# A change to a kernel

A Trainium2 kernel in raw Bass. Each change is traced through the code before it is run; then its result is given, and at the end why.

## The inputs

From the reference program:

~~~python
D_MODEL = 1024
BATCH = 1
SEQ = 256
DEPTH = 1
CHUNK = 64
Q_BLOCK = 128
HEAD_DIM = 64
D_MIX = D_MODEL
SB_HEADS = 8
SB_WIDTH = SB_HEADS * HEAD_DIM
RW_WIDTH = D_MIX - SB_WIDTH
RW_HEADS = RW_WIDTH // HEAD_DIM
DECAY_LORA = 64
AAA_LORA = 64
GATE_LORA = 128
RW_PROJ = 3 * RW_WIDTH + DECAY_LORA + AAA_LORA + GATE_LORA
PROJ_WIDTH = 3 * SB_WIDTH + RW_PROJ
D_FF = 2816
FFN_HALF = 0.5
RMS_EPS = 1e-6
LNX_EPS = 64e-5
GRID_W = 64
CTX_LEN = 256
EPS = 1e-6
N_HEADS = 8
HEAD_DIM_2 = D_MODEL // 16
QK_W = N_HEADS * 2 * HEAD_DIM_2
V_W = N_HEADS * 2 * HEAD_DIM_2
ATTN_SCALE = HEAD_DIM_2 ** -0.5
ROT_FREQS = HEAD_DIM_2 // 4
ROPE_BASE = 10000.0
LAMBDA_STD = 0.1
F_GROUPS = 4
F_GROUP_DIM = D_MODEL // 8
F_W = F_GROUPS * F_GROUP_DIM
Q_OFF = 0
K_OFF = Q_OFF + QK_W
V_OFF = K_OFF + QK_W
F_OFF = V_OFF + V_W
GA_OFF = F_OFF + F_W
GF_OFF = GA_OFF + D_MODEL
PROJ_W = GF_OFF + D_MODEL
N_GROUPS = 4
EXPERTS_PER_GROUP = 4
N_EXPERTS = N_GROUPS * EXPERTS_PER_GROUP
def setup_inputs(seed=0):
    out = dict(first_inputs(seed))
    for name, value in second_inputs(seed + 1).items():
        if name != "x":
            out[name + "_2"] = value
    return out
def setup_inputs(seed=0):
    import zlib
    import numpy as np
    out = dict(_drawn_inputs(seed))
    spreads = {}
    factors = {'sb_q_norm': 3.624,
     'sb_k_norm': 3.914,
     'rw_w2': 5.597,
     'rw_a0': 3.681,
     'rw_k_k': 4.615,
     'rw_k_a': 3.308,
     'rw_ln_w': 3.91,
     'rw_ln_b': 8.0,
     'norm_ffn2': 3.319,
     'b_mod_2': 3.524,
     'norm1_g_2': 8.0,
     'norm2_g_2': 6.545,
     'lam_q1_2': 64.0,
     'lam_k1_2': 64.0,
     'lam_q2_2': 5.192,
     'lam_k2_2': 4.702,
     'subln_g_2': 8.0,
     'b_router_group_2': 8.0,
     'b_router_expert_2': 8.0,
     'final_g_2': 8.106}
    for name, (base, spread) in spreads.items():
        noise = np.random.default_rng([zlib.crc32(name.encode()), seed]).standard_normal(out[name].shape)
        drawn = base * np.exp(spread * noise) if base else spread * noise
        out[name] = __import__('jax').numpy.asarray(drawn.astype(out[name].dtype))
    for name, factor in factors.items():
        out[name] = (out[name] * factor).astype(out[name].dtype)
    return out
~~~

## The kernel

This version passes the check below. Parts that the changes do not touch are left out, as marked.

~~~python
from contextlib import ExitStack
import numpy as np
import concourse.bass as bass
from concourse import mybir
P = 128
F32 = mybir.dt.float32
F32R = mybir.dt.float32r
U32 = mybir.dt.uint32
ACT = mybir.ActivationFunctionType
ALU = mybir.AluOpType
AX_X = mybir.AxisListType.X
T = 256
# ... lines 13 to 19 left out
NCH = T // CH
# ... lines 21 to 29 left out
HI_RING = 3
# ... lines 31 to 40 left out
def constant_table():
# ... lines 42 to 70 left out
    kn = 2 * np.pi * (np.outer(tok, tok) % T) / T
# ... lines 72 to 106 left out
MATRICES = ["x", "ffn1_gate", "ffn1_up", "ffn1_down", "w_in", "rw_w2", "rw_a2", "rw_g2", "w_out", "ffn2_gate",
            "ffn2_up", "ffn2_down", "ctx_2", "w_mod_2", "w_in_2", "w_attn_out_2", "w_four_out_2", "w_out_2",
            "w_router_group_2", "w_router_expert_2", "w_exp_gate_2", "w_exp_up_2", "w_exp_down_2"]
def build(nc, a, out):
    ctx = ExitStack()
# ... lines 112 to 130 stand in the diff
                         ("route_max", 1), ("route_diff", 1), ("chosen", 1), ("tables", 10), ("rounds", 1)],
        }
        for what, count, tags in (("ss", 2, ("n1", "n2", "n3", "ctx", "n4", "n5", "n6")),
                                  ("root", 2, ("n1", "n2", "n3", "ctx", "n4", "n5", "n6")),
# ... lines 135 to 146 left out
        for group, events in shared.items():
            count = 0
            for name, n in events:
                base[name] = (group, count)
                count += n
        def S(name):
            group = base.get(name, (name, 0))[0]
            if group not in sems:
                sems[group] = ctx.enter_context(nc.semaphore(group))
            return sems[group]
        def W(name, n):
            before = base.get(name, (name, 0))[1]
            return S(name), n + before if before else n
        def sb(name, shape):
            return ctx.enter_context(nc.sbuf_tensor(name, shape, F32))
# ... lines 162 to 171 left out
        arena, arena_r = with_r("arena", [P, 27 * 1024])
        modc = sb("modc", [P, 48])
        small = sb("small", [P, 72])
        ps = ctx.enter_context(nc.psum_tensor("ps", [P, 8, 512], F32))
# ... lines 176 to 178 left out
        def V(name, i=0):
            at, _ = VEC_AT[name]
            return vec[:, at + i:at + i + 1]
# ... lines 182 to 187 left out
        ident, ones, head_mean = C("ident"), C("ones"), C("head_mean")
# ... lines 189 to 192 left out
        def rows(n):
            return slot(n).rearrange("p (k n) -> p k n", k=2)
# ... lines 195 to 212 left out
        def last_first(last, fs):
            if last:
                return [(f, t) for t in range(TT) for f in fs]
            return [(f, t) for f in fs for t in range(TT)]
# ... lines 217 to 219 left out
        N_WIN = N_FFN1 + 3 * FFC
        N_WOUT = N_WIN + 13
        N_FFN2 = N_WOUT + 4
# ... lines 223 to 253 left out
        sig_w, cum, av, w_in_, w_inv, w_ex, g_rw = (tiles(j) for j in (6, 7, 8, 9, 10, 11, 12))
        kk, sq, kf = tiles(13), tiles(14), tiles(15)
        arz = A(16, 4096).rearrange("p (q k c j n) -> p q k c j n", q=2, k=4, c=NCH, j=2)
        b_bar, k_bar, bonus = tiles(20), tiles(21), tiles(22)
        vz = A(0, 2048).rearrange("p (q t n) -> p q t n", q=2, t=TT)
        b_tok = A(13).rearrange("p (t n) -> p t n", t=TT)
        k_tok = A(10).rearrange("p (t n) -> p t n", t=TT)
        ab_t, rb_t, ak_t, rk_t = (A(j).rearrange("p (i n) -> p i n", n=CH) for j in (6, 7, 8, 9))
        q_raw, kn = tiles(23), tiles(24)
        v_sb = A(25).rearrange("p (t n) -> p t n", t=TT)
        qz = A(4, 2048).rearrange("p (q k n) -> p q k n", q=2, k=4)
        sb_e, sb_sp, sb_att = ([A(j, 768).rearrange("p (h n) -> p h n", h=2) for j in js]
                               for js in ((23, 20), (11, 21), (15, 3)))
        mix = [tiles(26), tiles(2)]
# ... lines 268 to 272 left out
        y_rw, y_c, y_n = tiles(15), tiles(24), tiles(4)
        w_end = small[:, 0:16].rearrange("p (k c) -> p k c", k=4)
        ssum, rstd = small[:, 16:18], small[:, 18:20]
        sb_sq_q, sb_sq_k = tiles(14), tiles(3)
# ... lines 277 to 308 left out
        EPS_COL, LNX_COL = C("eps")[:, 0:1], C("eps")[:, 1:2]
        def banks(b0):
            return ps[:, b0:b0 + 2, :].rearrange("p b (f n) -> p (b f) n", f=2)
# ... lines 312 to 320 left out
        def _(sp):
            def load(n, src, it=None, per=0):
                if n >= RING:
                    sp.wait_ge(*W("w_used", at(n - RING + 1, it, per)))
# ... lines 325 to 380 left out
        def _(pool):
            def modulate(tag, places, pairs, first, vectors):
# ... lines 383 to 386 left out
                def chunk(b, it, done, load_next=True):
                    before = 2 * done + b
                    for i, (prod, o) in enumerate(vectors):
                        prod = prod[b]
                        pool.wait_ge(*W("mod_prod_" + tag, it * (2 * n) + (before * n + i + 1)))
                        pool.tensor_tensor(prod[:, 0:4, :], prod[:, 0:4, :], prod[:, 4:8, :], ALU.add).then_inc(
                            S("mod_half_" + tag), 1)
                        pool.wait_ge(*W("mod_half_" + tag, it * (4 * n) + (2 * (before * n + i) + 1)))
                        pool.tensor_tensor(prod[:, 0:2, :], prod[:, 0:2, :], prod[:, 2:4, :], ALU.add).then_inc(
                            S("mod_half_" + tag), 1)
                        pool.wait_ge(*W("mod_half_" + tag, it * (4 * n) + (2 * (before * n + i) + 2)))
                        pool.tensor_tensor(o[:, bass.ds(it * 512 + (done * 512 + b * 256), 256)], prod[:, 0, :],
                                           prod[:, 1, :], ALU.add).then_inc(S("mod_kept_" + tag), 1)
# ... lines 400 to 411 left out
            pool.wait_ge(*W("w_used", N_FFN1 + 3 * FFC))
# ... lines 413 to 417 left out
            pool.wait_ge(*W("gram_b_masked", 8))
# ... lines 419 to 432 left out
            pool.wait_ge(*W("w_used", N_FFN2))
# ... lines 434 to 439 left out
        def _(pe):
            def weight(n, it=None, per=0):
                pe.wait_ge(*W(f"w_in_slot{n % RING}", at(16 * (n // RING + 1), it, 16 * per // RING)))
            def split_weight(n, it=None, per=0):
                pe.wait_ge(*W("w_lo", at(n_split(n) + 1, it, per)))
            def mm(out_, lhsT, rhs, start=True, stop=True, group=False):
                return pe.matmul(out_, lhsT, rhs, start=start, stop=stop, skip_group_check=group)
# ... lines 447 to 462 left out
            def ffn(n0, tag):
                def half(n, bank, it, first=False):
# ... lines 465 to 472 left out
                    m.then_inc(S("w_used"), 1)
                def down(i, it=None):
# ... lines 475 to 477 left out
                    for f, t in last_first(i == FFC - 1, range(2)):
                            for h in range(2):
                                m = mm3(ps[:, 4 + 2 * t + h, :],
                                        [z[:, i % 2, f, t * P:(t + 1) * P] for z in (hid_hi, hid_lo)],
                                        [w[:, f, h * 512:(h + 1) * 512] for w in (hi_rows(n), lo_rows(n))],
                                        start=i == 0 and f == 0, stop=i == FFC - 1 and f == 1, group=True)
                            if i == FFC - 1 and (f, t) == (1, 0):
                                m.then_inc(S("tile_0"), 1)
                    m.then_inc(S("w_used"), 1)
                def chunk(i, it=None):
                    if i >= 2:
                        pe.wait_ge(*W(tag + "_silu", at(i - 1, it, 2)))
                    half(n0 + n_gate(i), 2 * (i % 2), it, i == 0)
                    if i >= 2:
                        pe.wait_ge(*W(tag + "_hidden", at(i - 1, it, 2)))
                    half(n0 + n_up(i), 2 * (i % 2) + 1, it)
# ... lines 494 to 501 left out
                    chunk(i)
                if n0 == N_FFN2:
                    pe.wait_ge(*W("mod_kept_2", 16))
                    pe.wait_ge(*W("f2_hidden", FFC))
# ... lines 506 to 522 stand in the diff
                return m
            pe.wait_ge(*W("ident_in", 16))
            norm_transposes("n1", 4)
            ffn(N_FFN1, "f1")
            pe.wait_ge(*W("mod_kept_1", 16))
# ... lines 528 to 545 left out
            def project(j, token_major=False):
                n = N_WIN + j
                weight(n)
                if j >= 4:
                    pe.wait_ge(*W("win_copied", j - 3))
                for f in range(2):
                    for k in range(KT):
                        if token_major:
                            m = mm(ps[:, j % 4, f * 256:(f + 1) * 256], h_t[:, k, f * P:(f + 1) * P],
                                   cols(n)[:, k, :], start=k == 0, stop=k == KT - 1)
                        else:
                            m = mm(ps[:, j % 4, f * T:(f + 1) * T], cols(n)[:, k, f * P:(f + 1) * P], h_t[:, k, :],
                                   start=k == 0, stop=k == KT - 1)
                m.then_inc(S("w_used"), 1)
            lora_w, lora_a, lora_g = small_w["w2"], small_w["a2"], small_w["g2"]
            def four(b0, f, sem):
                for k in range(4):
                    m = f(ps[:, b0 + k // 2, (k % 2) * T:(k % 2 + 1) * T], k)
                    if k % 2:
                        m.then_inc(S(sem), 1)
            project(0)
            project(1)
# ... lines 568 to 570 left out
            four(4, lambda o, k: mm(o, lora_w[0:64, k * P:(k + 1) * P], t_w[0:64, :]), "lora_w")
            four(6, lambda o, k: mm(o, lora_a[64:128, k * P:(k + 1) * P], x_wa[64:128, :]), "lora_a")
            project(2)
            project(3)
            pe.wait_ge(*W("sig_g", 1))
            pe.wait_ge(*W("sig_w", 4))
            four(4, lambda o, k: mm(o, lora_g[:, k * P:(k + 1) * P], s_g), "lora_g")
            project(4)
            pe.wait_ge(*W("kk_sq", 1))
            pe.wait_ge(*W("sig_a", 4))
            four(6, lambda o, k: mm(o, head_mean, sq[:, k, :]), "kk_ms")
            project(5)
            project(6)
            pe.wait_ge(*W("g_copied", 2))
            pe.wait_ge(*W("bonus_prod", 1))
# ... lines 586 to 615 stand in the diff
                        m = mm(ps[c * CH:(c + 1) * CH, b0 + h // 4, (h % 4) * P:(h % 4 + 1) * P],
                               src[:, h // 2, (2 * t + c) * CH:(2 * t + c + 1) * CH],
                               arz[:, h % 2, h // 2, 2 * t + c, :, :])
                    if h % 4 == 3:
                        m.then_inc(S(sem), 1)
            pe.wait_ge(*W("arz", 4))
            pe.wait_ge(*W("win_copied", 13))
            gram(b_bar, 0, 0, "gram_b")
# ... lines 624 to 629 stand in the diff
                g = p % 2
                if p < 2:
                    pe.wait_ge(*W("gram_b_masked", 4 * (p + 1)))
                else:
                    pe.wait_ge(*W("sb_expo", p - 1))
                for h in range(2):
                    mm(ps[:, 2 * g + h, 0:256], kn[:, p, 0:P], qz[:, h, p, :], group=True)
                    m = mm(ps[:, 2 * g + h, 256:384], kn[:, p, P:T], qz[:, h, p, P:T], start=False, group=True)
                m.then_inc(S("sb_z"), 1)
            def sb_sums(p):
                g = p % 2
                pe.wait_ge(*W("sb_sp", p + 1))
                for h in range(2):
                    sp_ = sb_sp[g][:, h, :]
                    mm(ps[:, 2 * g + h, 0:256], C("neg_tri"), sp_[:, 0:256], start=False, group=True)
                    mm(ps[:, 2 * g + h, 128:256], C("neg_ones"), sp_[:, 256:384], start=False, group=True)
                    m = mm(ps[:, 2 * g + h, 256:384], C("neg_tri"), sp_[:, 256:384], start=False, group=True)
# ... lines 647 to 699 left out
            for c in range(NCH):
# ... lines 701 to 705 left out
                for h in range(8):
                    o = ps[rows_, 0, h * CH:(h + 1) * CH]
                    if c:
                        mm(o, arz[:, h % 2, h // 2, c, 0, :], state[:, c % 2, h // 2, :], stop=False)
# ... lines 710 to 719 left out
                if c < NCH - 1:
                    for h in range(8):
                        o = ps[(h % 2) * HD:(h % 2 + 1) * HD, 4, (h // 2) * HD:(h // 2 + 1) * HD]
                        mm(o, b_tok[:, t, h * HD:(h + 1) * HD], u_z[:, c % 2, h * HD:(h + 1) * HD], stop=False)
                        m = mm(o, k_tok[:, t, h * HD:(h + 1) * HD], vz[:, c % 2, t, h * HD:(h + 1) * HD],
# ... lines 725 to 728 left out
                for h in range(8):
                    o = ps[(h % 2) * HD:(h % 2 + 1) * HD, 2 + c % 2, (h // 2) * CH:(h // 2 + 1) * CH]
                    if c:
                        mm(o, state[:, c % 2, h // 2, :], arz[:, h % 2, h // 2, c, 1, :], stop=False)
                    mm(o, u_z[:, c % 2, h * HD:(h + 1) * HD], rb_t[:, 8 * t + h, :], start=c == 0, stop=False)
# ... lines 734 to 745 stand in the diff
            pe.wait_ge(*W("mod_cols", 3))
            pe.wait_ge(*W("f2_hidden", FFC))
            norm_transposes("ctx", 0, ctx_x)
            def product(j, group, part=slice(0, 2)):
# ... lines 750 to 754 left out
                if group == "v":
# ... lines 756 to 760 left out
                else:
                    for f in range(2):
                        for k in range(KT):
                            if group == "k":
# ... lines 765 to 771 left out
                if part.stop == 2:
                    m.then_inc(S("w_used"), 1)
# ... lines 774 to 794 left out
            mm(ps[:, 1, 0:2], ones, small[:, 34:36]).then_inc(S("lam_sum"), 1)
# ... lines 796 to 843 left out
            for c in range(2):
# ... lines 845 to 851 left out
                m.then_inc(S("w_used"), 1)
            for c in range(4):
# ... lines 854 to 862 left out
                m.then_inc(S("w_used"), 1)
            for c in range(4):
# ... lines 865 to 867 left out
                for f, t in last_first(c == 3, range(2)):
# ... lines 869 to 873 left out
                        if c == 3 and (f, t) == (1, 0):
                            m.then_inc(S("tile_0"), 1)
                m.then_inc(S("w_used"), 1)
# ... lines 877 to 910 left out
            with pe.Fori(0, n_r * (E // 2)) as i:
# ... lines 912 to 921 left out
                for e in range(2):
                    for w in range(2):
                        for c in range(2):
# ... lines 925 to 930 left out
                            m.then_inc(S("w_used"), 1)
# ... lines 932 to 941 left out
                for e in range(2):
                    for c in range(2):
# ... lines 944 to 951 left out
                        m.then_inc(S("w_used"), 1)
# ... lines 953 to 957 left out
        def _(act):
            def f(out_, in_, func, **kw):
                return act.activation(out_, in_, func, **kw)
            def norm(tag):
                for t in range(TT):
# ... lines 963 to 966 left out
                    f(xn[:, t, :], x[:, t, :], ACT.Square, accum_out=ssum[:, t:t + 1]).then_inc(S(tag + "_ss"), 1)
                    act.wait_ge(*W(tag + "_ss", t + 1))
                    f(rstd[:, t:t + 1], ssum[:, t:t + 1], ACT.Sqrt, scale=1.0 / D, bias=EPS_COL).then_inc(
                        S(tag + "_root"), 1)
            def norm_cols(tag, gain, shift=None, b0=0, c=1):
                for k in range(4, 8):
                    act.wait_ge(*W(tag + "_turned", k // 2 + 1))
                    f(hall[:, c, k, :], ps[:, b0 + k // 2, (k % 2) * T:(k % 2 + 1) * T], ACT.Identity,
                      scale=gain(k), bias=shift(k) if shift else 0.0).then_inc(S(tag + "_cols_a"), 1)
# ... lines 976 to 980 left out
            def split(n, it=None, per=0):
                act.wait_ge(*W(f"w_in_slot{n % RING}", at(16 * (n // RING + 1), it, 16 * per // RING)))
                if n >= HI_RING:
                    act.wait_ge(*W("w_used", at(n - HI_RING + 1, it, per)))
                f(hi(n), slot(n), ACT.Copy).then_inc(S("w_hi"), 1)
# ... lines 986 to 997 left out
            for g in range(2):
                first = ROW_AT["b_mod_2"][0] + (2 + 3 * g) * D
                act.dma_start(gate_rows[0:1, g * D:(g + 1) * D], a["rows"][:, first:first + D]).then_inc(
                    S("gate_rows"), 16)
            def ffn(n0, tag):
                def chunk(i, it=None):
                    act.wait_ge(*W("w_used", at(n0 + n_gate(i) + 1, it, 6)))
# ... lines 1005 to 1027 left out
            def copy_out(j):
                act.wait_ge(*W("w_used", N_WIN + j + 1))
# ... lines 1030 to 1040 left out
                f(o, bank, ACT.Copy).then_inc(S("win_copied"), 1)
# ... lines 1042 to 1046 left out
            for k in range(4):
                act.wait_ge(*W("lora_w", k // 2 + 1))
                f(sig_w[:, k, :], ps[:, 4 + k // 2, (k % 2) * T:(k % 2 + 1) * T], ACT.Sigmoid,
                  bias=V("rw_w0", k)).then_inc(S("sig_w"), 1)
            for k in range(4):
                act.wait_ge(*W("lora_a", k // 2 + 1))
                f(av[:, k, :], ps[:, 6 + k // 2, (k % 2) * T:(k % 2 + 1) * T], ACT.Sigmoid,
                  bias=V("rw_a0", k)).then_inc(S("sig_a"), 1)
# ... lines 1055 to 1065 left out
            f(sq, kk, ACT.Square).then_inc(S("kk_sq"), 1)
            for h in range(2):
                act.wait_ge(*W("lora_g", h + 1))
                f(g_rw[:, 2 * h:2 * h + 2, :], ps[:, 4 + h, :].rearrange("p (f n) -> p f n", f=2),
                  ACT.Copy).then_inc(S("g_copied"), 1)
            copy_out(4)
            act.wait_ge(*W("kk_ms", 2))
            f(sq, banks(6), ACT.Sqrt, scale=float(HD)).then_inc(S("kk_norm"), 1)
            copy_out(5)
            copy_out(6)
# ... lines 1076 to 1100 stand in the diff
                act.wait_ge(*W("sb_z", p + 1))
                if p == 0:
                    act.wait_ge(*W("gram_k", 4))
                if p >= 2:
# ... lines 1105 to 1109 left out
                f(sb_e[g], sb_e[g], ACT.Ln, bias=1.0).then_inc(S("sb_ln"), 1)
# ... lines 1111 to 1120 left out
            for j in range(2):
                act.wait_ge(*W("sb_o", 2 * j + 2))
                f(sq[:, 2 * j:2 * j + 2, :], ps[:, 4 + j, :].rearrange("p (f n) -> p f n", f=2),
                  ACT.Square).then_inc(S("sbo_sq"), 1)
            act.wait_ge(*W("sbo_ms", 2))
            f(kn, banks(6), ACT.Sqrt, bias=EPS_COL).then_inc(S("sbo_root"), 1)
# ... lines 1127 to 1136 left out
            for c in range(NCH):
# ... lines 1138 to 1141 left out
                act.wait_ge(*W("rec_y", c + 1))
                f(y_rw[:, :, c * CH:(c + 1) * CH], ps[:, 2 + c % 2, 0:256].rearrange("p (k n) -> p k n", k=4),
                  ACT.Copy).then_inc(S("y_kept"), 1)
            for j in range(2):
# ... lines 1146 to 1152 stand in the diff
                split(N_FFN2 + n)
            norm("n3")
            norm_cols_hi("n3", lambda k: V("norm_ffn2", k))
            for t in range(TT):
                act.wait_ge(*W(f"ctx_in{t}", 16))
                f(A(23 + t), ctx_x[:, t, :], ACT.Square, accum_out=small[:, 22 + t:23 + t]).then_inc(S("ctx_ss"), 1)
                act.wait_ge(*W("ctx_ss", t + 1))
                f(small[:, 24 + t:25 + t], small[:, 22 + t:23 + t], ACT.Sqrt, scale=1.0 / D,
                  bias=EPS_COL).then_inc(S("ctx_root"), 1)
            ffn(N_FFN2, "f2")
# ... lines 1163 to 1168 left out
            split(N_WIN2)
# ... lines 1170 to 1172 left out
            split(N_WIN2 + 1)
            norm("n4")
            split(N_WIN2 + 2)
# ... lines 1176 to 1178 left out
            for j in range(22):
                act.wait_ge(*W("w_used", N_WIN2 + j + 1))
# ... lines 1181 to 1188 left out
                elif j < 12:
                    f(v_all[:, :, (j - 8) * 256:(j - 7) * 256], banks(b0), ACT.Copy).then_inc(S("w2_copied"), 1)
# ... lines 1191 to 1198 left out
            def attend(h):
                for t in range(TT):
# ... lines 1201 to 1204 left out
                    for i in range(2):
                        f(probs[n % 4][:, i, :], ps[:, 4 + 2 * t + i, :], ACT.Exp, scale=HD ** -0.5,
                          bias=small[:, 28 + 2 * t + i:29 + 2 * t + i],
                          accum_out=small[:, 36 + 2 * (n % 4) + i:37 + 2 * (n % 4) + i]).then_inc(S("att_p"), 1)
            def keep_head(h):
# ... lines 1210 to 1212 left out
                f(heads_sq[:, h, :], heads[:, h, :], ACT.Square).then_inc(S("heads_sq"), 1)
            attend(0)
            act.wait_ge(*W("lam_sum", 1))
            f(small[:, 32:34], ps[:, 1, 0:2], ACT.Exp).then_inc(S("lam_exp"), 1)
# ... lines 1217 to 1232 left out
            act.dma_start(row_f, a["rows"][:, 0:1044]).then_inc(S("route_in"), 16)
            split(N_FO)
            for j in range(4):
                act.wait_ge(*W("heads_ss", j + 1))
                f(heads_rms[:, 2 * j:2 * j + 2, :], halves(4 + j), ACT.Sqrt, scale=1.0 / P,
                  bias=EPS_COL).then_inc(S("heads_root"), 1)
# ... lines 1239 to 1276 left out
            with act.Fori(0, n_r * (E // 2)) as i:
                act.wait_ge(*W("gathered", i * 2 + 3))
                for k in range(4, 8):
                    f(h_sel[:, k, :], ps[:, 1, (k - 4) * P:(k - 3) * P], ACT.Identity, scale=mod(3, k),
                      bias=mod(2, k)).then_inc(S("h_sel_a"), 1)
                for e in range(2):
                    half = slice(e * SLOTS, (e + 1) * SLOTS)
                    act.wait_ge(*W("w_used", i * 12 + (N_EXP + 4 * e + 2)))
# ... lines 1285 to 1287 left out
                act.wait_ge(*W("w_used", i * 12 + (N_EXP + 12)))
                f(y_e[:, 0:512], ps[:, 2, :], ACT.Copy).then_inc(S("y_kept_a"), 1)
            for t in range(TT):
                act.wait_ge(*W("x5_done", 2 * (t + 1)))
                f(gated[:, t, :], x[:, t, :], ACT.Square, accum_out=ssum[:, t:t + 1]).then_inc(S("n6_ss"), 1)
                act.wait_ge(*W("n6_ss", t + 1))
                f(rstd[:, t:t + 1], ssum[:, t:t + 1], ACT.Sqrt, scale=1.0 / D, bias=EPS_COL).then_inc(
                    S("n6_root"), 1)
        @block.vector
        def _(v):
            steps = [0]
            def link(ins):
                steps[0] += 1
                ins.then_inc(S("v_step"), 1)
                v.wait_ge(*W("v_step", steps[0]))
            stt, ts, tt = v.scalar_tensor_tensor, v.tensor_scalar, v.tensor_tensor
            def norm_rows(tag):
                for t in range(TT):
                    v.wait_ge(*W(tag + "_root", t + 1))
                    link(v.reciprocal(rstd[:, t:t + 1], rstd[:, t:t + 1]))
                    ts(xn[:, t, :], x[:, t, :], rstd[:, t:t + 1], None, ALU.mult).then_inc(
                        S(tag + "_scaled"), 1)
            def split(n, it=None, per=0):
                v.wait_ge(*W("w_hi", at(n_split(n) + 1, it, per)))
                tt(lo(n), slot(n), hi(n), ALU.subtract).then_inc(S("w_lo"), 1)
            def norm_cols_lo(tag, gain):
                for k in range(KT):
                    v.wait_ge(*W(tag + "_hi", (k // 2 + 1) * 2))
                    stt(h_lo[:, k, :], ps[:, 4 + k // 2, (k % 2) * T:(k % 2 + 1) * T], gain(k), h_hi[:, k, :],
                        ALU.mult, ALU.subtract).then_inc(S(tag + "_lo"), 1)
# ... lines 1318 to 1327 left out
            def add_rows(tag, used, scale):
                tile_0_of = {"x1_done": 1, "x2_done": 2, "x3_done": 3}
                for t in range(TT):
                    v.wait_ge(*(W("w_used", used) if t else W("tile_0", tile_0_of[tag])))
                    for h in range(2):
                        s = slice(h * 512, (h + 1) * 512)
                        stt(x[:, t, s], ps[:, 4 + 2 * t + h, :], scale, x[:, t, s], ALU.mult, ALU.add).then_inc(
# ... lines 1335 to 1351 left out
            def ffn(n0, tag):
                def chunk(i, it=None):
# ... lines 1354 to 1356 left out
                    v.wait_ge(*W("w_used", at(n0 + n_up(i) + 1, it, 6)))
                    v.wait_ge(*W(tag + "_silu", at(i + 1, it, 2)))
                    if i >= 2:
                        v.wait_ge(*W("w_used", at(n0 + n_down(i - 2) + 1, it, 6)))
# ... lines 1361 to 1367 left out
                    tt(h_low, h, h_high, ALU.subtract).then_inc(S(tag + "_hidden"), 1)
# ... lines 1369 to 1386 left out
            def mod_columns(pieces):
                for j, bias, gain in pieces:
# ... lines 1389 to 1392 left out
                    stt(c_, c_, 1.0, vec[:, g0:g0 + 8], ALU.add, ALU.mult).then_inc(S("mod_cols"), 1)
# ... lines 1394 to 1401 left out
            def shift(j):
                v.wait_ge(*W("win_copied", j + 1))
# ... lines 1404 to 1418 left out
            v.tensor_tensor_scan(cum.rearrange("p k n -> p (k n)"), r_scan, sig_w.rearrange("p k n -> p (k n)"),
                                 0.0, ALU.mult, ALU.add).then_inc(S("cum"), 1)
            v.wait_ge(*W("cum", 1))
            tt(sig_w, cum, sig_w, ALU.subtract).then_inc(S("cum"), 1)
            shift(2)
            v.wait_ge(*W("shifted", 3))
            for k in range(4):
                ts(kk[:, k, :], xk[:, k, :], V("rw_k_k", k), None, ALU.mult).then_inc(S("kk_raw"), 1)
# ... lines 1427 to 1430 left out
            link(stt(kf, kf, 1.0, xk, ALU.add, ALU.mult))
# ... lines 1432 to 1434 left out
            for k in range(4):
                m = stt(bonus[:, k, :], xr[:, k, :], V("rw_r_k", k), kf[:, k, :], ALU.mult, ALU.mult)
            m.then_inc(S("bonus_prod"), 1)
            v.wait_ge(*W("kk_norm", 1))
            link(ts(sq, sq, 1e-12, None, ALU.max))
            link(v.reciprocal(sq, sq))
            stt(kk, kk, 1.0, sq, ALU.mult, ALU.mult).then_inc(S("kk_unit"), 1)
            v.wait_ge(*W("kk_unit", 1))
# ... lines 1443 to 1447 left out
            v.wait_ge(*W("g_copied", 2))
            for j, src, scale, w in ((0, kk, "neg_half", w_ex), (1, xr, "half", w_in_)):
                for q in range(2):
                    stt(arz[:, q, :, :, j, :].rearrange("p k c n -> p (k c) n"), chunks(src),
                        C(scale)[:, q:q + 1], chunks(w), ALU.mult, ALU.mult).then_inc(S("arz"), 1)
            shift(5)
            shift(6)
# ... lines 1455 to 1471 stand in the diff
            v.wait_ge(*W("w_end", 1))
            for sem, ab, rb, b0 in (("gram_b", ab_t, rb_t, 0), ("gram_k", ak_t, rk_t, 4)):
                for j in range(4):
                    v.wait_ge(*W(sem, j + 1))
# ... lines 1476 to 1480 left out
            def sb_softplus(p):
                g = p % 2
                v.wait_ge(*W("sb_ln", p + 1))
                link(stt(sb_sp[g], ps[:, 2 * g:2 * g + 2, 0:384], 0.0, sb_e[g], ALU.max, ALU.add))
                tt(sb_sp[g], sb_sp[g], both("causal"), ALU.mult).then_inc(S("sb_sp"), 1)
            def sb_exponent(p):
# ... lines 1487 to 1490 left out
                stt(sb_att[g], ps[:, 2 * g:2 * g + 2, 0:384], 0.0, both("causal_add"), ALU.min,
                    ALU.add).then_inc(S("sb_expo"), 1)
# ... lines 1493 to 1503 left out
            for level in range(6):
                for t in range(TT):
                    i = 2 * level + t
                    s8 = slice(8 * t, 8 * t + 8)
                    if level < 5:
                        v.wait_ge(*W("inv_t", i + 1))
                        tt(inv_t[:, s8, :], inv_t[:, s8, :], ps[:, 2, :].rearrange("p (i n) -> p i n", n=CH),
                           ALU.add).then_inc(S("t_added"), 1)
                    v.wait_ge(*W("inv_tt", i + 1))
                    tt(inv_tt[:, s8, :], inv_tt[:, s8, :], ps[:, 3, :].rearrange("p (i n) -> p i n", n=CH),
                       ALU.add).then_inc(S("tt_added"), 1)
            for c in range(NCH):
# ... lines 1516 to 1519 left out
                if c < NCH - 1:
                    v.wait_ge(*W("rec_state", c + 1))
                    sums = ps[:, 4, 0:256].rearrange("p (k n) -> p k n", k=4)
                    if c:
                        v.wait_ge(*W("rec_y", c))
                        link(tt(state_sum, sums, state[:, c % 2, :, :], ALU.add))
                        sums = state_sum
                    tt(state[:, (c + 1) % 2, :, :], sums, w_end[:, :, c].unsqueeze(2).broadcast_to([P, 4, HD]),
                       ALU.mult).then_inc(S("state"), 1)
# ... lines 1529 to 1543 stand in the diff
            norm_rows("n3")
            norm_cols_lo("n3", lambda k: V("norm_ffn2", k))
            for t in range(TT):
                v.wait_ge(*W("ctx_root", t + 1))
                link(v.reciprocal(small[:, 24 + t:25 + t], small[:, 24 + t:25 + t]))
                ts(ctx_x[:, t, :], ctx_x[:, t, :], small[:, 24 + t:25 + t], None, ALU.mult).then_inc(
                    S("ctx_scaled"), 1)
            ffn(N_FFN2, "f2")
            v.wait_ge(*W("mod_sums", 2))
            mod_columns([(0, 0, "norm1_g_2"), (2, 0, "norm1_g_2")])
            split(N_WIN2)
            add_rows("x3_done", N_FFN2 + 3 * FFC, 0.5)
# ... lines 1556 to 1558 left out
            tt(small[:, 34:36], vec[:, l0:l0 + 2], vec[:, l0 + 2:l0 + 4], ALU.mult).then_inc(S("lam_prod"), 1)
            ts(small[:, 44:45], V("subln_g_2"), 1.0 - LAM_INIT, None, ALU.mult).then_inc(S("head_gain"), 1)
            v.wait_ge(*W("mod_cols", 3))
            def low(c, tag):
                v.wait_ge(*W(tag + "_high", 1))
                tt(both_lo[:, c], hall[:, c], both_hi[:, c], ALU.subtract).then_inc(S(tag + "_lo"), 1)
            norm_cols("ctx", lambda k: mod(5, k), lambda k: mod(4, k), 0, 0)
            low(0, "ctx")
            split(N_WIN2 + 1)
# ... lines 1568 to 1573 left out
            for j in range(8):
# ... lines 1575 to 1582 left out
                if j < 4:
                    tt(k_all[:, 2 * j:2 * j + 2, T:2 * T], rope_raw[g], rope_sh[g], ALU.add).then_inc(
# ... lines 1585 to 1597 left out
            def row_max(n):
# ... lines 1599 to 1602 left out
                ts(small[:, 28 + 2 * t:30 + 2 * t], mx, -HD ** -0.5, None, ALU.mult).then_inc(S("att_max"), 1)
            def combine(n):
# ... lines 1605 to 1608 left out
                tt(s_[:, 1:2], s_[:, 1:2], small[:, 45:46], ALU.mult).then_inc(S("att_r"), 1)
# ... lines 1610 to 1614 left out
                stt(o, probs[n % 4][:, 1, :], s_[:, 1:2], o, ALU.mult, ALU.add).then_inc(S("att_a"), 1)
# ... lines 1616 to 1625 left out
            def invert(j):
                v.wait_ge(*W("heads_root", j + 1))
                hr = heads_rms[:, 2 * j:2 * j + 2, :]
                v.reciprocal(hr, hr).then_inc(S("heads_inv"), 1)
            def four_rest(g):
                v.wait_ge(*W("four_hi", g + 1))
                tt(four_lo[:, 2 * g:2 * g + 2, :], four_t[:, 2 * g:2 * g + 2, :], four_hi[:, 2 * g:2 * g + 2, :],
                   ALU.subtract).then_inc(S("four_lo"), 1)
# ... lines 1634 to 1641 left out
            for j in range(2):
# ... lines 1643 to 1646 left out
                stt(ho, ho, small[:, 44:45], heads_rms[:, s4, :], ALU.mult, ALU.mult).then_inc(S("heads_normed"), 1)
# ... lines 1648 to 1650 left out
                tt(heads_lo[:, s4, :], ho, heads_hi[:, s4, :], ALU.subtract).then_inc(S("heads_lo"), 1)
            v.wait_ge(*W("gates_sig", 2))
            for c in range(2):
                v.wait_ge(*W("w_used", N_FO + c + 1))
                tt(y_mix[:, 4 * c:4 * c + 4, :], gf[:, 4 * c:4 * c + 4, :], banks(2 * c), ALU.mult).then_inc(
# ... lines 1656 to 1658 left out
            for c in range(4):
# ... lines 1660 to 1662 left out
                v.wait_ge(*W("w_used", N_AO + c + 1))
                link(tt(ga[:, s2, :], ga[:, s2, :], ps[:, 4 + c, :].rearrange("p (f n) -> p f n", f=2), ALU.mult))
                tt(y_mix[:, s2, :], y_mix[:, s2, :], ga[:, s2, :], ALU.add).then_inc(S("y_mix"), 1)
                split(N_O2 + c)
                v.wait_ge(*W("y_mix_hi", c + 1))
                tt(y_mix_lo[:, s2, :], y_mix[:, s2, :], y_mix_hi[:, s2, :], ALU.subtract).then_inc(
                    S("y_mix_lo"), 1)
            def add_gated(tag, gate, b0, used=None):
                for t in range(TT):
                    v.wait_ge(*(W("moe_sum", t + 1) if used is None else W("w_used", used) if t else
                                W("tile_0", 4)))
                    for h in range(2):
                        s = slice(h * 512, (h + 1) * 512)
                        link(tt(gated[:, t, s], ps[:, b0 + 2 * t + h, :], gb[:, gate, s], ALU.mult))
                        tt(x[:, t, s], x[:, t, s], gated[:, t, s], ALU.add).then_inc(S(tag), 1)
# ... lines 1678 to 1698 left out
            tt(r4(6), r4(0), b4(r1(2)), ALU.subtract).then_inc(S("route_max"), 1)
# ... lines 1700 to 1710 left out
            tt(r1(8), r1(15), r1(12), ALU.subtract).then_inc(S("route_diff"), 1)
            tt(rt(4), rt(13), rt(16), ALU.add).then_inc(S("chosen"), 1)
# ... lines 1713 to 1727 left out
            for r in range(4):
                tab = lambda m: m[:, 32 * r:32 * r + 32].rearrange("p (e t) -> p e t", t=TT)
                ts(tab(pos_tab), turned(rt(20)), -float(SLOTS * r), None, ALU.add).then_inc(S("tables"), 1)
                v.tensor_copy(tab(gate_tab), turned(rt(19))).then_inc(S("tables"), 1)
            ts(pos_tab[:, 128:132], C("iota")[:, 0:4], 0.0, None, ALU.mult).then_inc(S("tables"), 1)
            ts(gate_tab[:, 128:132], C("iota")[:, 0:4], 0.0, None, ALU.mult).then_inc(S("tables"), 1)
# ... lines 1734 to 1791 left out
~~~

## The check

Each version is built for the chip and then run in the instruction-level simulator with its race detector on. The run must end, and the outputs must be finite and agree with the reference within bounds. A version can fail by a data race, a semaphore race, a deadlock, NaN or inf, wrong values, a read of memory that it has not written, or a refusal by the build. The simulator fills memory that was never written with NaN and refuses most reads of bytes that still belong to an earlier tile.

## Change 1, to the kernel above

~~~diff
--- before.py
+++ after.py
@@ -112,19 +112,19 @@
     with ctx:
         shared = {
             "act_mix": [("tanh_w", 1), ("sig_g", 1), ("sig_w", 4), ("sig_a", 4), ("decays", 3), ("w_end", 1),
-                        ("kk_sq", 1), ("g_copied", 2), ("kk_norm", 1), ("q_sq", 1), ("b_tok", 2), ("k_sq", 1),
-                        ("q_root", 1), ("k_tok", 2), ("k_root", 1)],
+                        ("kk_sq", 1), ("g_copied", 2), ("kk_norm", 1), ("q_sq", 1), ("q_root", 1), ("k_sq", 1),
+                        ("b_tok", 2), ("k_root", 1), ("k_tok", 2)],
             "act_rms": [("sbo_sq", 2), ("sbo_root", 1), ("y_sq", 2), ("y_root", 1)],
             "act_tail": [("dft_mid", 4), ("gates_sig", 2), ("heads_hi", 2), ("y_mix_hi", 4),
                          ("route_exp", 2)],
             "pe_mix": [("lora_w", 2), ("lora_a", 2), ("lora_g", 2), ("kk_ms", 2), ("bonus_sum", 2),
-                       ("v_turned", 2), ("b_turned", 2), ("k_turned", 2), ("q_ms", 2), ("k_ms", 2),
+                       ("q_ms", 2), ("v_turned", 2), ("b_turned", 2), ("k_ms", 2), ("k_turned", 2),
                        ("gram_b", 4), ("gram_k", 4)],
             "pe_rms": [("sbo_ms", 2), ("y_mean", 2), ("y_var", 2)],
             "pe_tail": [("heads_ss", 4), ("dft_1", 4), ("dft_2", 2), ("logits", 1), ("places", 1), ("moe_sum", 2),
                         ("final_gain", 1)],
                         "dve_mix": [("cum", 2), ("kk_raw", 4), ("bonus_prod", 1), ("kk_unit", 1), ("b_bar", 1), ("k_bar", 1),
-                        ("arz", 4), ("bonus_v", 1), ("v_tok", 4), ("qz", 2), ("kn", 1), ("gram_b_masked", 8),
+                        ("arz", 4), ("bonus_v", 1), ("qz", 2), ("v_tok", 4), ("kn", 1), ("gram_b_masked", 8),
                         ("gram_k_masked", 8)],
             "dve_out": [("sb_out", 4), ("y_centred", 2), ("rw_out", 1)],
             "dve_tail": [("lam_prod", 1), ("head_gain", 1), ("y_four", 2), ("y_mix", 4),
@@ -506,17 +506,17 @@
                     mod_columns(0, mod_acc_2)
                     mod_columns(32, ctx_acc).then_inc(S("mod_sums"), 1)
                 down(FFC - 1)
-            def out_rows(n0, lhs):
-                for c in range(4):
-                    weight(n0 + c)
-                    for f, t in last_first(c == 3, range(2)):
-                            for h in range(2):
-                                m = mm(ps[:, 4 + 2 * t + h, :], lhs(2 * c + f)[:, t * P:(t + 1) * P],
-                                       rows(n0 + c)[:, f, h * 512:(h + 1) * 512],
-                                       start=c == 0 and f == 0, stop=c == 3 and f == 1, group=True)
-                            if c == 3 and (f, t) == (1, 0):
-                                m.then_inc(S("tile_0"), 1)
-                    m.then_inc(S("w_used"), 1)
+            def out_rows(n0, c):
+                weight(n0 + c)
+                for f, t in last_first(c == 3, range(2)):
+                    lhs = mix[c // 2][:, 2 * (c % 2) + f, :]
+                    for h in range(2):
+                        m = mm(ps[:, 4 + 2 * t + h, :], lhs[:, t * P:(t + 1) * P],
+                               rows(n0 + c)[:, f, h * 512:(h + 1) * 512],
+                               start=c == 0 and f == 0, stop=c == 3 and f == 1, group=True)
+                    if c == 3 and (f, t) == (1, 0):
+                        m.then_inc(S("tile_0"), 1)
+                m.then_inc(S("w_used"), 1)
             def mod_columns(at_, sums):
                 for k in range(16):
                     m = mm(ps[:, 0, at_ + k:at_ + k + 1], sums[:, k * P:(k + 1) * P], ones[:, 0:1])
@@ -586,30 +586,30 @@
             four(4, lambda o, k: mm(o, head_mean, bonus[:, k, :]), "bonus_sum")
             project(7)
             project(8)
+            project(9)
             def by_token(src, b0, sem):
                 for t in range(TT):
                     for k in range(4):
                         m = pe.transpose(ps[:, b0 + t, k * P:(k + 1) * P], src[:, k, t * P:(t + 1) * P], ident)
                     m.then_inc(S(sem), 1)
+            pe.wait_ge(*W("bonus_v", 1))
+            pe.wait_ge(*W("q_sq", 1))
+            four(4, lambda o, k: mm(o, head_mean, sb_sq_q[:, k, :]), "q_ms")
             pe.wait_ge(*W("kk_norm", 1))
             pe.wait_ge(*W("shifted", 7))
             by_token(xv, 6, "v_turned")
-            project(9)
-            pe.wait_ge(*W("bonus_v", 1))
+            project(10)
+            pe.wait_ge(*W("q_root", 1))
             pe.wait_ge(*W("b_bar", 1))
             by_token(b_bar, 4, "b_turned")
-            project(10)
+            project(11, True)
             pe.wait_ge(*W("v_tok", 4))
+            pe.wait_ge(*W("k_sq", 1))
+            four(6, lambda o, k: mm(o, head_mean, sb_sq_k[:, k, :]), "k_ms")
+            project(12, True)
+            pe.wait_ge(*W("k_root", 1))
             pe.wait_ge(*W("k_bar", 1))
             by_token(k_bar, 6, "k_turned")
-            project(11, True)
-            project(12, True)
-            pe.wait_ge(*W("b_tok", 2))
-            pe.wait_ge(*W("q_sq", 1))
-            four(4, lambda o, k: mm(o, head_mean, sb_sq_q[:, k, :]), "q_ms")
-            pe.wait_ge(*W("k_tok", 2))
-            pe.wait_ge(*W("k_sq", 1))
-            four(6, lambda o, k: mm(o, head_mean, sb_sq_k[:, k, :]), "k_ms")
             def gram(src, t, b0, sem):
                 for h in range(8):
                     for c in range(2):
@@ -624,6 +624,8 @@
             gram(b_bar, 1, 2, "gram_b")
             pe.wait_ge(*W("qz", 2))
             pe.wait_ge(*W("kn", 1))
+            pe.wait_ge(*W("k_tok", 2))
+            pe.wait_ge(*W("b_tok", 2))
             gram(k_bar, 0, 4, "gram_k")
             gram(k_bar, 1, 6, "gram_k")
             def sb_scores(p):
@@ -734,12 +736,14 @@
                     m = mm(o, vz[:, c % 2, t, h * HD:(h + 1) * HD], rk_t[:, 8 * t + h, :], start=False)
                 m.then_inc(S("rec_y"), 1)
             pe.wait_ge(*W("y_kept", 4))
-            four(4, lambda o, k: mm(o, head_mean, y_rw[:, k, :]), "y_mean")
+            four(0, lambda o, k: mm(o, head_mean, y_rw[:, k, :]), "y_mean")
+            out_rows(N_WOUT, 0)
             pe.wait_ge(*W("y_sq", 2))
-            four(6, lambda o, k: mm(o, head_mean, sq[:, k, :]), "y_var")
+            four(2, lambda o, k: mm(o, head_mean, sq[:, k, :]), "y_var")
+            out_rows(N_WOUT, 1)
             pe.wait_ge(*W("rw_out", 1))
-            pe.wait_ge(*W("y_centred", 2))
-            out_rows(N_WOUT, lambda k: mix[k // 4][:, k % 4, :])
+            out_rows(N_WOUT, 2)
+            out_rows(N_WOUT, 3)
             norm_transposes("n3", 4)
             ffn(N_FFN2, "f2")
             pe.wait_ge(*W("ctx_scaled", 2))
@@ -1076,25 +1080,25 @@
             copy_out(7)
             copy_out(8)
             act.wait_ge(*W("win_copied", 9))
-            act.wait_ge(*W("bonus_v", 1))
+            act.wait_ge(*W("kk_unit", 1))
             f(sb_sq_q, q_raw, ACT.Square).then_inc(S("q_sq"), 1)
             copy_out(9)
+            act.wait_ge(*W("q_ms", 2))
+            f(sb_sq_q, banks(4), ACT.Sqrt, bias=EPS_COL).then_inc(S("q_root"), 1)
             copy_out(10)
+            act.wait_ge(*W("win_copied", 11))
+            f(sb_sq_k, kn, ACT.Square).then_inc(S("k_sq"), 1)
             for t in range(TT):
                 act.wait_ge(*W("b_turned", t + 1))
                 f(b_tok[:, t, :], ps[:, 4 + t, :], ACT.Copy).then_inc(S("b_tok"), 1)
-            act.wait_ge(*W("win_copied", 11))
-            f(sb_sq_k, kn, ACT.Square).then_inc(S("k_sq"), 1)
             copy_out(11)
+            act.wait_ge(*W("k_ms", 2))
+            f(sb_sq_k, banks(6), ACT.Sqrt, bias=EPS_COL).then_inc(S("k_root"), 1)
             copy_out(12)
-            act.wait_ge(*W("q_ms", 2))
-            f(sb_sq_q, banks(4), ACT.Sqrt, bias=EPS_COL).then_inc(S("q_root"), 1)
             act.wait_ge(*W("arz", 4))
             for t in range(TT):
                 act.wait_ge(*W("k_turned", t + 1))
                 f(k_tok[:, t, :], ps[:, 6 + t, :], ACT.Copy).then_inc(S("k_tok"), 1)
-            act.wait_ge(*W("k_ms", 2))
-            f(sb_sq_k, banks(6), ACT.Sqrt, bias=EPS_COL).then_inc(S("k_root"), 1)
             def sb_log(p):
                 g = p % 2
                 z = ps[:, 2 * g:2 * g + 2, 0:384]
@@ -1146,7 +1150,7 @@
                 act.wait_ge(*W("y_centred", j + 1))
                 f(sq[:, 2 * j:2 * j + 2, :], y_c[:, 2 * j:2 * j + 2, :], ACT.Square).then_inc(S("y_sq"), 1)
             act.wait_ge(*W("y_var", 2))
-            f(y_n, banks(6), ACT.Sqrt, bias=LNX_COL).then_inc(S("y_root"), 1)
+            f(y_n, banks(2), ACT.Sqrt, bias=LNX_COL).then_inc(S("y_root"), 1)
             for t in range(TT):
                 act.dma_start(ctx_x[:, t, :], a["ctx_2"][t * P:(t + 1) * P, :]).then_inc(S(f"ctx_in{t}"), 16)
             for n in range(HI_RING):
@@ -1455,17 +1459,17 @@
             v.wait_ge(*W("bonus_sum", 2))
             v.wait_ge(*W("shifted", 7))
             stt(bonus, banks(4), float(HD), xv, ALU.mult, ALU.mult).then_inc(S("bonus_v"), 1)
+            v.wait_ge(*W("q_root", 1))
+            link(v.reciprocal(sb_sq_q, sb_sq_q))
+            for q in range(2):
+                stt(qz[:, q, :, :], q_raw, small[:, 20 + q:21 + q], sb_sq_q, ALU.mult, ALU.mult).then_inc(
+                    S("qz"), 1)
             v.wait_ge(*W("arz", 4))
             for t in range(TT):
                 v.wait_ge(*W("v_turned", t + 1))
                 for q in range(2):
                     ts(vz[:, q, t, :], ps[:, 6 + t, :], C("half")[:, q:q + 1], None, ALU.mult).then_inc(
                         S("v_tok"), 1)
-            v.wait_ge(*W("q_root", 1))
-            link(v.reciprocal(sb_sq_q, sb_sq_q))
-            for q in range(2):
-                stt(qz[:, q, :, :], q_raw, small[:, 20 + q:21 + q], sb_sq_q, ALU.mult, ALU.mult).then_inc(
-                    S("qz"), 1)
             v.wait_ge(*W("k_root", 1))
             link(v.reciprocal(sb_sq_k, sb_sq_k))
             stt(kn, kn, V("sb_k_norm"), sb_sq_k, ALU.mult, ALU.mult).then_inc(S("kn"), 1)
@@ -1529,15 +1533,20 @@
             for j in range(2):
                 v.wait_ge(*W("y_mean", j + 1))
                 tt(y_c[:, 2 * j:2 * j + 2, :], y_rw[:, 2 * j:2 * j + 2, :],
-                   ps[:, 4 + j, :].rearrange("p (f n) -> p f n", f=2), ALU.subtract).then_inc(S("y_centred"), 1)
+                   ps[:, j, :].rearrange("p (f n) -> p f n", f=2), ALU.subtract).then_inc(S("y_centred"), 1)
+            for k in range(4):
+                m = ts(bonus[:, k, :], bonus[:, k, :], V("rw_ln_b", k), None, ALU.add)
+            link(m)
+            link(tt(bonus, bonus, g_rw, ALU.mult))
+            v.wait_ge(*W("y_centred", 2))
+            v.wait_ge(*W("y_sq", 2))
+            for k in range(4):
+                m = stt(y_c[:, k, :], y_c[:, k, :], V("rw_ln_w", k), g_rw[:, k, :], ALU.mult, ALU.mult)
+            link(m)
             v.wait_ge(*W("y_root", 1))
             link(v.reciprocal(y_n, y_n))
             link(tt(y_n, y_c, y_n, ALU.mult))
-            for k in range(4):
-                m = ts(y_n[:, k, :], y_n[:, k, :], V("rw_ln_w", k), V("rw_ln_b", k), ALU.mult, ALU.add)
-            link(m)
-            link(tt(y_n, y_n, bonus, ALU.add))
-            tt(mix[1], y_n, g_rw, ALU.mult).then_inc(S("rw_out"), 1)
+            tt(mix[1], y_n, bonus, ALU.add).then_inc(S("rw_out"), 1)
             for n in range(HI_RING):
                 split(N_FFN2 + n)
             add_rows("x2_done", N_WOUT + 4, 1.0)
~~~

### Trace

1. Hunks in order.
   - Tables: `act_mix`, `pe_mix` and `dve_mix` are re-ordered.
   - PE `out_rows`: one call per chunk c, with its operand from `mix[c // 2]`.
   - PE projections: `project(9)` to `project(12)`, q_ms and k_ms (banks 4-5 and 6-7), and the transposes move.
   - PE gram_k: gains waits on `k_tok` and `b_tok`.
   - PE tail: y_mean goes to banks 0-1 and y_var to banks 2-3. Chunks 0 and 1 of `out_rows` precede `rw_out`.
   - ACT: q_sq waits `kk_unit`. q_root, k_sq and k_root move up, and y_root reads `banks(2)`.
   - DVE: qz precedes v_tok. The output normalisation is refactored over `bonus`, `y_c` and `g_rw`.

2. Do the shared bases match the issue order? ACT issues kk_norm, q_sq, q_root, k_sq, b_tok x2, k_root, k_tok x2, and the table has that order. PE issues bonus_sum, q_ms, v_turned, b_turned, k_ms, k_turned, gram_b, gram_k, two each before the grams, as listed. DVE issues arz 4, bonus_v 1, qz 2, v_tok 4, kn 1, as listed. ACT and DVE are strict FIFO and matmuls complete in program order, as the Trainium skill's TensorE page says. Each threshold therefore names one producer, and no semaphore race follows.

3. Can the new chain deadlock?
   - `project(9)` needs win_copied 6, met by copy_out(5).
   - q_sq needs copy_out(8) and kk_unit, neither of which depends on q_ms. q_root sits after copy_out(9), whose project(9) precedes q_ms.
   - `project(10)` needs win_copied 7, and b_turned needs q_root. `project(11)` needs win_copied 8.
   - v_tok needs v_turned and, by DVE order, qz and q_root, all already reachable. k_sq needs copy_out(10).
   - Before k_root, ACT does b_tok (b_turned is issued) and copy_out(11) (project(11) is issued). `project(12)` needs win_copied 9. k_turned then waits k_root, and copy_out(12) can run. No cycle forms.

4. PSUM reuse in this part.
   - Banks 4-5: bonus_sum is read by bonus_v, and PE waits `bonus_v`. q_ms is read by q_root, and PE waits `q_root` before b_turned. b_tok reads it, and gram_k waits `b_tok` 2.
   - Banks 6-7: kk_norm is waited before v_turned. v_tok 4 is waited before k_ms, k_root before k_turned, and k_tok 2 before gram_k.
   - Banks 0-3: `win_copied` 13 still precedes gram_b. Each reader is covered.

5. SBUF reuse: `sb_sq_q` and `sq` are both `tiles(14)`. The last printed DVE reader of sq is `stt(kk, kk, 1.0, sq...)`, which increments kk_unit. `act.wait_ge(*W("kk_unit", 1))` closes the overwrite that bonus_v used to guard.

6. Did bonus_v guard more? `b_tok` is A(13), the same tile as `kk`, which the arz instructions read. ACT no longer waits bonus_v. However, b_tok waits b_turned, and PE waited bonus_v (after arz in DVE order) before q_ms and hence before b_turned. `k_tok` is A(10), `w_inv`, behind `arz` 4 and k_turned, which waits k_bar. Both are ordered through PE.

7. `sb_sq_k` is tile 3. It is now written after copy_out(10), which waits w_used of project(10). PE issues that after v_turned and after its bonus_v wait. Even if xv or xr lived in tile 3, the older reads are finished. kn (tile 24) is complete by `win_copied` 11.

8. qz occupies tiles 4-5 and is now written ahead of DVE's wait on `v_turned` and before project(12). Could xv or h_t be there? q_root orders neither of those PE reads. The lines defining xv and h_t are left out, so no overlap is shown. vz in tiles 0-1 was already written before project(12), so it gives no new clue.

9. PE tail banks. y_mean goes to 0-1 after `y_kept` 4. Their solve results feed the last chunk's matmuls, but the exact waits lie in omitted lines. y_var goes to 2-3, which the y_kept copies have read, closed by `y_kept` 4. `out_rows` chunk 0 starts in banks 4-7. Banks 6-7 were last read in print by sbo_root, an earlier ACT instruction than y_kept, so FIFO completion covers it. Bank 4's last state read feeds `state`, which chunk c=3 consumes. The out_rows `start` is only at c == 0 and f == 0 in each of banks 4-7, and the interleaved y_var touches other banks. Accumulation survives.

10. Who writes `mix[0]` before chunk 0 now? Formerly `rw_out` covered it. `sb_out` precedes `y_centred` in dve_out, so its lines lie in omitted DVE code before the mean loop. The final tt_added or later chunk results reach PE only after earlier DVE work if sb_out is placed before the level loop; that placement is not printed. Chunk 2 reads mix[1] behind `rw_out`, and chunk 3 follows. tile_0 still increments once, at c == 3, and w_used still four times.

11. Arithmetic: formerly (y*r*w + b + bonus)*g. Now bonus becomes (bonus + b)*g and y_c becomes y_c*w*g, and the result is y_c*r + bonus. These are equal. The in-place write of y_c waits `y_sq` 2 (ACT's read) and `y_centred` 2 (its own write). `link(m)` on the fourth instruction covers the preceding three under FIFO. Operands are SBUF [P,256] with [P,1] scalars, which is legal. y_centred reads `ps[:, j, :]`, matching `four(0, ...)`. y_root reads `banks(2)`, matching `four(2, ...)`.

12. w_used now advances before rw_out. ACT `split(N_FFN2)` waits w_used N_WOUT + 2, since HI_RING is 3, and chunk 1 gives that while DVE may still read y_n, y_c, bonus and g_rw. Does `hi(N_FFN2)` share their tiles 4, 24, 22 or 12? Its definition is left out. The second split needs chunk 2 and therefore `rw_out`. DVE's own splits follow rw_out. Only that one buffer is exposed, and no printed line shows an overlap.

13. Weighing: counts, cycles, printed banks and algebra all close. Residual risks, most serious first, are `hi(N_FFN2)` overlapping live mixer tiles, qz over xv or h_t, and mix[0] read without rw_out. Each would be a race, but none is established. The riskiest new access with printed support is b_tok over kk, closed by `pe.wait_ge(*W("bonus_v", 1))` ahead of q_ms. The forecast is a pass, with moderate confidence.

Verdict before the run: it passes the check (chance of passing: 64 in 100).

### Result

The version passed the check.

## Why change 1 passed

A near version failed with a data race:

~~~text
RaceCondition: Single-core race (core 0)
READ(arena) without proper synchronization with prior op WRITE(arena) which is DVE instruction #343, but this READ is only synchronized with DVE instructions through #342.
Prior Instruction I-7744 : DVE TensorTensor wait:S[pe_rms]>=3 out=[dt.float32@arena_set+24576:[[27648, 128], [1, 512]]] in=[dt.float32@arena_set+15360:[[27648, 128], [1, 512]], dt.float32@ps_set:[[4096, 128], [1, 512]]] op=AluOpType.subtract  update:S[dve_out]++1
[cut]
~~~

From that version to this one:

~~~diff
--- before.py
+++ after.py
@@ -1537,13 +1537,16 @@
             for k in range(4):
                 m = ts(bonus[:, k, :], bonus[:, k, :], V("rw_ln_b", k), None, ALU.add)
-                stt(y_rw[:, k, :], y_c[:, k, :], V("rw_ln_w", k), g_rw[:, k, :], ALU.mult, ALU.mult)
             link(m)
             link(tt(bonus, bonus, g_rw, ALU.mult))
-            split(N_FFN2)
+            v.wait_ge(*W("y_centred", 2))
+            v.wait_ge(*W("y_sq", 2))
+            for k in range(4):
+                m = stt(y_c[:, k, :], y_c[:, k, :], V("rw_ln_w", k), g_rw[:, k, :], ALU.mult, ALU.mult)
+            link(m)
             v.wait_ge(*W("y_root", 1))
             link(v.reciprocal(y_n, y_n))
-            link(tt(y_n, y_rw, y_n, ALU.mult))
+            link(tt(y_n, y_c, y_n, ALU.mult))
             tt(mix[1], y_n, bonus, ALU.add).then_inc(S("rw_out"), 1)
-            for n in range(1, HI_RING):
+            for n in range(HI_RING):
                 split(N_FFN2 + n)
             add_rows("x2_done", N_WOUT + 4, 1.0)
~~~

The easiest place to break was the read of `y_c` on VectorE, the engine that writes it. `tt(y_c..., y_rw..., ps[:, j, :]..., ALU.subtract)` is followed by the multiply by `V("rw_ln_w", k)` and `g_rw`. `v.wait_ge(*W("y_centred", 2))` orders that read after both halves are written. `v.wait_ge(*W("y_sq", 2))` lets ScalarE's Square finish before the in-place write.

The near version issued `stt(y_rw[:, k, :], y_c[:, k, :], ...)` inside the first loop with neither wait. The message names the j = 0 subtraction: `pe_rms` >= 3 is `sbo_ms` 2 plus one `y_mean`, its output at 24576 = 24 * 1024 is tile 24 (`y_c`), and its update is `dve_out`. The reader is cut; it is likely the k = 0 `stt`.

The rule comes from the message: a read must be synchronised with the earlier write, even on one engine. The Trainium skill's VectorE page agrees that the DRAIN does not make such a read safe. It also measured that one intervening op removed the stale read, and here the j = 1 subtraction and a `ts` intervene, so chip harm in the near version is unproven.

The trace in hindsight. The forecast was right. Step 11 decided it: it names `y_centred` 2 and `y_sq` 2 as the guards of the in-place write, which are the lines the near version lacks. 

Step 13 picked `b_tok` over `kk` as the riskiest access, whereas the near version broke at `y_c`.

Steps 8, 9, 10 and 12 rested partly on left-out lines: `xv` and `h_t`, the solve waits, the placement of `sb_out`, and `hi`. In the simulator the pass settles those doubts, as no race was reported; it does not show which left-out line closes each.

To carry over. When a normalisation is refactored so that VectorE reads or overwrites a tile it has just written, check for a wait or an explicit drain that covers that write (as `link(m)` on the fourth instruction covers the preceding three), and for a wait that covers every other engine's read before the in-place write.
